# A change to a kernel

A Trainium2 kernel in raw Bass. Each change is traced through the code before it is run; then its result is given, and at the end why.

## The inputs

From the reference program:

~~~python
D_MODEL = 1024
BATCH = 1
SEQ = 512
DEPTH = 1
GRID_W = 64
CTX_LEN = 256
D_MIX = D_MODEL
GLA_WIDTH = D_MIX // 2
POOL_WIDTH = D_MIX - GLA_WIDTH
GLA_HEADS = 4
GLA_DV = GLA_WIDTH // GLA_HEADS
GLA_DK = GLA_DV // 2
GLA_QK = GLA_HEADS * GLA_DK
GATE_RANK = 16
GATE_NORMALIZER = 16.0
GLA_CHUNK = 64
POOL_GROUPS = 4
POOL_GC = POOL_WIDTH // POOL_GROUPS
POOL_WINDOWS = (2, 4, 8, 16)
N_EXPERTS = 32
TOP_K = 4
D_FF = D_MODEL
SWIGLU_LIMIT = 7.0
SWIGLU_ALPHA = 1.702
EXPERT_BLOCK = 128
N_MOD = 6
EPS = 1e-6
D_IN = 2 * GLA_QK + 2 * GLA_WIDTH + 2 * GATE_RANK + POOL_WIDTH
SPLIT_POINTS = (GLA_QK, 2 * GLA_QK, 2 * GLA_QK + GLA_WIDTH, 2 * GLA_QK + 2 * GLA_WIDTH,
                2 * GLA_QK + 2 * GLA_WIDTH + GATE_RANK, 2 * GLA_QK + 2 * GLA_WIDTH + 2 * GATE_RANK)
DEPTH_2 = 2
PLE_DIM = 256
ROPE_THETA = 10000.0
NORM_EPS = 1e-6
Q_BLOCK = 128
RET_WIDTH = D_MODEL // 2
RET_HEADS = 8
RET_HEAD_DIM = RET_WIDTH // RET_HEADS
RET_CHUNK = 128
S5_GROUP = 16
S5_STATE = 64
def setup_inputs(seed=0):
    out = dict(first_inputs(seed))
    for name, value in second_inputs(seed + 1).items():
        if name != "x":
            out[name + "_2"] = value
    return out
def setup_inputs(seed=0):
    import zlib
    import numpy as np
    out = dict(_drawn_inputs(seed))
    spreads = {}
    factors = {'gla_norm_w': 4.098, 'b_gu': 5.493, 'b_down': 6.488, 'diff_lambda_q1_2': 6.033}
    for name, (base, spread) in spreads.items():
        noise = np.random.default_rng([zlib.crc32(name.encode()), seed]).standard_normal(out[name].shape)
        drawn = base * np.exp(spread * noise) if base else spread * noise
        out[name] = __import__('jax').numpy.asarray(drawn.astype(out[name].dtype))
    for name, factor in factors.items():
        out[name] = (out[name] * factor).astype(out[name].dtype)
    return out
~~~

## The kernel

This version passes the check below. Parts that the changes do not touch are left out, as marked.

~~~python
import numpy as np
import concourse.bass as bass
from concourse import mybir
F32 = mybir.dt.float32
F32R = mybir.dt.float32r
BF16 = mybir.dt.bfloat16
I32 = mybir.dt.int32
U32 = mybir.dt.uint32
ALU = mybir.AluOpType
ACT = mybir.ActivationFunctionType
AX = mybir.AxisListType
EPS = 1e-6
NRING = 18
SLOT = 1024
NUNIT = 4
UNIT = 1024
ARENA = 24064
NBLK = 47
STOP = None
LAMBDA_INIT = 0.8 - 0.6 * float(np.exp(-0.3))
TWO_PI = 2.0 * float(np.pi)
def const_tables():
# ... lines 23 to 32 left out
    out["iota"] = np.tile(np.arange(128, dtype=f), (128, 1))
    out["tok"] = (p[:, None] + 128 * np.arange(4)[None, :]).astype(f)
    out["pmod"] = np.tile((p % 32).astype(f)[:, None], (1, 4))
# ... lines 36 to 83 left out
def table_offsets():
    t = const_tables()
    at, out = 0, {}
# ... lines 87 to 90 left out
class Queue:
# ... lines 92 to 97 left out
    def wait(self, *toks):
        for sem, val in toks:
            if val > self.seen.get(sem, 0):
                self.seen[sem] = val
                self.ops.append((0, sem, val))
    def do(self, fn, *toks, inc=True, chain=True):
        self.wait(*toks)
        if self.chained and chain:
            self.wait(self.now)
        if inc:
            self.n += 1
        self.ops.append((1, fn, inc))
        return self.now
    def dma(self, sem, counts, fn, *toks):
        self.wait(*toks)
        counts[sem] = counts.get(sem, 0) + 16
        self.ops.append((2, fn, sem))
# ... lines 115 to 130 left out
def build(nc, ins, out):
    TOFF, _ = table_offsets()
# ... lines 133 to 135 left out
    KC = sb("KC", [128, 256])
    COLS = sb("COLS", [128, 160])
    MOD = sb("MOD", [128, 96])
    SM = sb("SM", [128, 256])
    BPT = sb("BPT", [128, 1536])
    base = (nc.sbuf_base + 31) // 32 * 32
    ar = nc.alloc_sbuf_tensor_at("arena", [128, ARENA], F32, offset=base)
# ... lines 143 to 146 left out
    PB = [nc.alloc_psum_tensor(f"pb{i}", [128, 512], F32) for i in range(8)]
    hm_d = nc.dram_tensor("hm_scratch", (512, 1024), F32).ap()
    y_d = nc.dram_tensor("y_scratch", (NBLK * 128, 1024), F32).ap()
    ident = KC[:, 0:128]
    ones = KC[:, 128:256]
    def sem(name):
        return nc.alloc_semaphore(name)
    V = Queue(sem("s_dve"), True)
    A = Queue(sem("s_act"), True)
    G = Queue(sem("s_pool"), True)
    P = Queue(sem("s_pe"), False)
    S = Queue(sem("s_sp"), False)
# ... lines 159 to 163 left out
    def load(q, name, dst, src, *toks):
        if name not in s_small:
            s_small[name] = sem("s_" + name)
        return q.dma(s_small[name], counts, lambda e: e.dma_start(dst, src), *toks)
    def a(lo, n, shape=None):
        v = ar[:, lo:lo + n]
        if shape is not None:
            v = v.rearrange("p (a b) -> p a b", b=shape)
        return v
    def barrier():
        toks = [q.now for q in QS]
        for q in QS:
            q.wait(*[t for t in toks if t[1]])
# ... lines 177 to 187 left out
    class Stream:
# ... lines 189 to 220 left out
        def fetch(self):
            for w in self.pieces[self.raws:]:
# ... lines 223 to 229 left out
                w.tok = self.S.dma(sem_, self.counts, lambda e, d=dst, s_=src: e.dma_start(d, s_()), *old.free)
                self.raws += 1
        def convert(self):
            self.fetch()
            while self.conv_ok():
                u = self.units[self.conv_n]
                wait = [self.units[u.i - NUNIT].free] if u.i >= NUNIT else []
# ... lines 237 to 241 left out
                t = self.A.do(lambda e, h=h, raw=raw: e.activation(h, raw, ACT.Copy), u.w.tok, *wait, chain=False)
# ... lines 243 to 279 left out
    bfree = [[] for _ in range(8)]
    turn = [0]
    inuse = []
    jobs, slow = [], []
    def bank(held=()):
        while True:
            b = turn[0] % 8
            turn[0] += 1
            if b not in held and b not in inuse:
                return b
    def step():
        for some in (jobs, slow):
            while some:
                for _ in some[0]:
                    return
                some.pop(0)
    def finish_jobs():
        while jobs:
            step()
    def wsrc(w, rows, lo, n):
        return w[:, lo:lo + n].rearrange("(j p) n -> p j n", p=128)
    def mm(outp, lhsT, rhs, start, stop, *toks, inc=False):
        return P.do(lambda e: e.matmul(outp, lhsT, rhs, start=start, stop=stop, skip_group_check=True),
                    *toks, inc=inc)
    def tp(outp, in_, *toks, inc=False):
        k = in_.shape[0]
        return P.do(lambda e: e.transpose(outp, in_, ident[0:k, 0:k]), *toks, inc=inc)
    def vtt(o, x, y, op, *toks, q=None):
        return (q or V).do(lambda e: e.tensor_tensor(o, x, y, op), *toks)
    def vts(o, x, s1, s2, op0, op1, *toks, q=None):
        if op1 is None:
            return (q or V).do(lambda e: e.tensor_scalar(o, x, s1, None, op0), *toks)
        return (q or V).do(lambda e: e.tensor_scalar(o, x, s1, s2, op0, op1), *toks)
    def stt(o, x, s, y, op0, op1, *toks):
        return V.do(lambda e: e.scalar_tensor_tensor(out=o, in0=x, scalar=s, in1=y, op0=op0, op1=op1), *toks)
    def act(o, x, f, *toks, bias=None, scale=None, accum=None):
        kw = {}
        if bias is not None:
            kw["bias"] = bias
        if scale is not None:
            kw["scale"] = scale
        if accum is not None:
            kw["accum_out"] = accum
        return A.do(lambda e: e.activation(o, x, f, **kw), *toks)
    def copy(q, o, x, *toks):
        if q is A:
            return act(o, x, ACT.Copy, *toks)
        return q.do(lambda e: e.tensor_copy(o, x), *toks)
# ... lines 328 to 336 left out
    def dense(widths, x_fn, kt, evac, *toks, mode="fm", ntile=4, held=(), n=512):
        for c, width in enumerate(widths):
            nt = (width // 128) if mode == "fm" else ntile
            banks = [bank(held) for _ in range(nt)]
            inuse.extend(banks)
            k0 = 0
            while k0 < kt:
                u = W.unit()
                assert u.n == width, (u.n, width)
                g = u.kt
                last = k0 + g == kt
                for m in range(nt):
                    b = banks[m]
                    for k in range(g):
                        kk = k0 + k
                        st = kk == 0
                        tk = ([u.tok] if m == 0 and k == 0 else []) + (bfree[b] if st else [])
                        xt_ = []
                        if mode == "fm":
                            x = x_fn(kk)
                            t = mm3(PB[b][:, 0:n], (u.h[:, k, m * 128:(m + 1) * 128], u.l[:, k, m * 128:(m + 1) * 128]),
                                    x[0:2], st, last and k == g - 1, *tk, *toks, *x[2:], inc=(k == g - 1))
                        else:
                            x = x_fn(kk, m)
                            t = mm3(PB[b][:, 0:width], x[0:2], (u.h[:, k, :], u.l[:, k, :]), st,
                                    last and k == g - 1, *tk, *toks, *x[2:], inc=(k == g - 1))
                    if last:
                        evac(c, m, b, t)
                k0 += g
                W.done(u, P.now)
                if not last:
                    step()
            for b in banks:
                inuse.remove(b)
            step()
    def norm_stat(src, nk, T, sq, r, scale, *toks, mat=None, b=None):
        b = bank() if b is None else b
        m_ = ones if mat is None else mat
        pt = [None, None]
        for k in range(nk):
            w = [pt[k % 2]] if pt[k % 2] else []
            t = act(sq[k % 2][:, 0:T], src(k), ACT.Square, *w, *toks)
            pt[k % 2] = mm(PB[b][:, 0:T], m_, sq[k % 2][:, 0:T], k == 0, k == nk - 1, t,
                           *(bfree[b] if k == 0 else []), inc=True)
        t = vts(r, PB[b][:, 0:T], scale, EPS, ALU.mult, ALU.add, pt[(nk - 1) % 2], *toks)
        bfree[b] = [t]
        t = act(r, r, ACT.Sqrt, t)
        t = V.do(lambda e: e.reciprocal(r, r), t)
        return t
    def norm_apply(src, dst, nk, r_, gain, shift, *toks):
        for k in range(nk):
            t = stt(dst(k), src(k), gain(k), r_, ALU.mult, ALU.mult, *toks)
            if shift is not None:
                act(dst(k), dst(k), ACT.Identity, t, bias=shift(k))
# ... lines 391 to 411 left out
    def hk(k):
        return H[:, k * 512:(k + 1) * 512]
    I = ins
# ... lines 415 to 448 left out
    at = 0
# ... lines 450 to 473 left out
    at = 0
# ... lines 475 to 483 left out
        for t_ in range(4):
            t = tp(PB[b][:, t_ * 128:(t_ + 1) * 128], xt[:, t_, k * 128:(k + 1) * 128], tx, *bfree[b], inc=t_ == 3)
        q = V
        bfree[b] = [copy(q, hk(k), PB[b][:, :], t)]
    for k in range(8):
        b = bank()
        for t_ in range(2):
            t = tp(PB[b][:, t_ * 128:(t_ + 1) * 128], ct[:, t_, k * 128:(k + 1) * 128], tc, *bfree[b], inc=t_ == 1)
        q = V
        bfree[b] = [copy(q, HC[:, k, :], PB[b][:, 0:256], t)]
# ... lines 494 to 498 left out
    bfree[b] = [t_cols]
    barrier()
# ... lines 501 to 507 left out
    t_rx = norm_stat(hk, 8, 512, sq, rx, 1.0 / 1024)
    t_rc = norm_stat(lambda k: HC[:, k, :], 8, 256, sq, rc, 1.0 / 1024)
    mcol = MOD[:, :].rearrange("p (j s) -> p j s", s=2)
    tmod = [None, None]
    def ada(c, mr):
        b = bank()
        inuse.append(b)
        for k in range(8):
# ... lines 516 to 518 left out
            t = mm(PB[b][0:2, :], cc[:, k, :], wv[:, k % 2, :], k == 0, k == 7, w.tok, t_cc, *bfree[b], inc=k % 2 == 1)
# ... lines 520 to 523 left out
        inuse.remove(b)
        t = copy(A, mr, PB[b][0:2, :], t, *([tmod[0]] if tmod[0] else []))
        bfree[b] = [t]
        yield
        b = bank()
        for j in range(4):
            t = tp(PB[b][:, 2 * j:2 * j + 2], mr[:, j * 128:(j + 1) * 128], t, *bfree[b], inc=j == 3)
# ... lines 531 to 534 left out
        bfree[b] = [t]
        yield
    for c in range(4):
        jobs.append(ada(c, ar[0:2, 1024:1536]))
    finish_jobs()
    def M(i, k, s=0):
        return mcol[:, i * 8 + k, s:s + 1]
    gm = SM[:, 32:64].rearrange("p (a k) -> p a k", k=8)
    for s in range(2):
        vts(gm[:, s, :], mcol[:, 8:16, s], 1.0, None, ALU.add, None)
# ... lines 545 to 547 left out
    for k in range(8):
        tnx += norm_split(lambda _, k=k: hk(k), lambda _, k=k: HNh[:, k, 0:512], lambda _, k=k: HNl[:, k, 0:512], 1, rx,
                          lambda _, k=k: gm[:, 0, k:k + 1], lambda _, k=k: M(0, k, 0), ntmp, t_rx, V.now)
        tnc += norm_split(lambda _, k=k: HC[:, k, :], lambda _, k=k: HNh[:, k, 512:768],
                          lambda _, k=k: HNl[:, k, 512:768], 1, rc, lambda _, k=k: gm[:, 1, k:k + 1],
                          lambda _, k=k: M(0, k, 1), ntmp[1:], t_rc, V.now)
    ZB = a(23040, 1024)
    tz = G.do(lambda e: e.memset(ZB, 0.0))
    t_zero = load(G, "zero", y_d[4096:NBLK * 128, :].rearrange("(b p) d -> p b d", p=128),
# ... lines 557 to 560 left out
    MX = a(2560, 4096, 512)
    PT = a(4608, 2048, 512)
    VT = a(6656, 3072, 512)
    RX = ar[0:32, 9728:10496]
# ... lines 565 to 569 left out
    for u_ in range(4):
        u = W.unit()
        for m in range(4):
            for k in range(2):
                kk = 2 * u_ + k
                l_ = (u.h[:, k, m * 128:(m + 1) * 128], u.l[:, k, m * 128:(m + 1) * 128])
                t = mm3(PB[banks[m]][:, :], l_, xh(kk), kk == 0, kk == 7, u.tok, tnx[kk], *bfree[banks[m]], inc=k == 1)
# ... lines 577 to 583 left out
        W.done(u, P.now)
    for m in range(6):
        b = banks[m]
        dst = QX[:, m, :] if m < 2 else KX[:, m - 2, 0:512] if m < 4 else KX[:, m - 4, 512:768]
        bfree[b] = [copy(V if m % 2 else A, dst, PB[b][:, 0:dst.shape[-1]], P.now)]
    dense([512], xtok, 8,
          lambda c, m, b, t: bfree.__setitem__(b, [copy(V if m % 2 else A, VT[:, m, :], PB[b][:, :], t)]),
          mode="tm", ntile=6)
    dense([512], xh, 8,
          lambda c, m, b, t: bfree.__setitem__(b, [act(GX[:, m, :], PB[b][:, :], ACT.Silu, t)]))
    u = W.unit()
    for lo, n in ((0, 512), (512, 256)):
        b = bank()
        for k in range(8):
            t = mm3(PB[b][:, 0:n], (u.h[:, k, :], u.l[:, k, :]), (HNh[:, k, lo:lo + n], HNl[:, k, lo:lo + n]), k == 0,
                    k == 7, u.tok, *bfree[b], inc=k == 7)
        bfree[b] = [copy(V, RX[:, lo:lo + n], PB[b][0:32, 0:n], t)]
    W.done(u, P.now)
    dense([512], xtok, 8,
          lambda c, m, b, t: bfree.__setitem__(b, [copy(V if m % 2 else A, PT[:, m, :], PB[b][:, :], t)]),
          mode="tm", ntile=4)
    barrier()
    wp = a(18688, 512, 128)
    tw = load(A, "wpool", wp, I["w_pool"][0].rearrange("g c d -> c g d"))
    pl = a(10496, 2048, 512)
    for g in range(4):
        b = bank()
        for j in range(4):
# ... lines 612 to 614 left out
            t = mm(PB[b][:, :], PT[:, j, g * 128:(g + 1) * 128], pv[:, j % 2, :], j == 0, j == 3, w.tok, *bfree[b],
# ... lines 616 to 618 left out
        bfree[b] = [copy(A, pl[:, g, :], PB[b][:, :], t)]
    for g in range(4):
        b = bank()
        t = mm(PB[b][:, :], wp[:, g, :], pl[:, g, :], True, True, A.now, tw, *bfree[b], inc=True)
        bfree[b] = [vts(MX[:, 4 + g, :], PB[b][:, :], C("pscale", g), None, ALU.mult, None, t)]
    barrier()
    for c in range(4, 12):
        slow.append(ada(c, ar[0:2, 22272:22784]))
    BC = a(10496, 3072, 768)
    E1 = a(13568, 3072, 768)
    wg = ar[0:32, 16640:17152]
    tz = V.do(lambda e: e.memset(wg, 0.0))
    load(A, "wgk", wg[0:16, 0:256], I["w_gk_f"][0], tz)
    tg = load(A, "wgk", wg[16:32, 256:512], I["w_gk_b"][0])
    smask = a(17152, 768)
    tsm = load(A, "scan", smask, I["tabs"][:, TOFF["scan"][0]:TOFF["scan"][0] + 768])
    for c4 in range(4):
        for lo, n in ((0, 512), (512, 256)):
            b = bank()
            t = mm(PB[b][:, 0:n], wg[:, c4 * 128:(c4 + 1) * 128], RX[:, lo:lo + n], True, True, tg, *bfree[b], inc=True)
            t = vts(BC[:, c4, lo:lo + n], PB[b][:, 0:n], C("bgk", c4), None, ALU.add, None, t)
            bfree[b] = [t]
            act(E1[:, c4, lo:lo + n], BC[:, c4, lo:lo + n], ACT.Abs, t)
            step()
# ... lines 643 to 651 left out
        V.do(lambda e, s=src, d=dst: e.tensor_tensor_scan(d, smask, s, 0.0, ALU.mult, ALU.add), tsm)
    BC = E1
    barrier()
    AB = [a(10496, 512), a(11008, 512)]
    mk = a(11520, 1024, 512)
    tm1 = load(A, "mask", mk[:, 0, :], I["tabs"][:, TOFF["maskf"][0]:TOFF["maskf"][0] + 512])
    tm1 = load(A, "mask", mk[:, 1, :], I["tabs"][:, TOFF["maskb"][0]:TOFF["maskb"][0] + 512])
    dec = a(12544, 12)
    X0 = 16640
    KU = a(X0, 768)
    KUT = a(X0 + 768, 768, 128)
    ST = a(X0 + 1536, 2048, 256)
    QM, KM, QB = a(X0 + 3584, 512), a(X0 + 4096, 512), a(X0 + 4608, 512)
# ... lines 665 to 667 left out
    for ht in range(2):
        OB = [bank(), bank()]
        held = ()
        inuse.extend(OB)
        for d in range(2):
            barrier()
            step()
# ... lines 675 to 679 left out
            t1 = act(KU, KU, ACT.Exp, t, scale=1.0 / 16)
# ... lines 681 to 684 left out
            t2 = act(KM, QM, ACT.Exp, t, scale=-1.0 / 16)
            t3 = act(QM, QM, ACT.Exp, scale=1.0 / 16)
            t4 = act(QB, BC[:, cb, 0:512], ACT.Exp, scale=1.0 / 16)
            tku = vtt(KU, KU, KX[:, ht, :], ALU.mult, t1)
            tkm = vtt(KM, KM, KX[:, ht, 0:512], ALU.mult, t2)
            tqm = stt(QM, QM, 0.125, QX[:, ht, :], ALU.mult, ALU.mult, t3)
            tqb = stt(QB, QB, 0.125, QX[:, ht, :], ALU.mult, ALU.mult, t4)
            for j0, nj in ((0, 4), (4, 2)):
                b = bank(held)
                for j in range(nj):
                    t = tp(PB[b][:, j * 128:(j + 1) * 128], KU[:, (j0 + j) * 128:(j0 + j + 1) * 128], tku, *bfree[b],
# ... lines 696 to 699 left out
            step()
            for hl in range(2):
                b = bank(held)
                ps = slice(hl * 64, hl * 64 + 64)
                for j in range(4):
                    js = slice(j * 128, (j + 1) * 128)
                    t = mm(PB[b][:, js], KM[ps, js], QM[ps, js], j == 0, j == 3, tqm, tkm, *bfree[b], inc=j == 3)
# ... lines 707 to 710 left out
                for j in range(4):
                    js = slice(j * 128, (j + 1) * 128)
                    h4 = 2 * ht + hl
                    mm(PB[OB[hl]][:, js], VT[:, j, h4 * 128:(h4 + 1) * 128], AB[hl][:, js],
# ... lines 715 to 718 left out
            for i, n in enumerate(order):
                if i % 4 == 0:
                    ub = [bank(held), bank(held)]
                    for i2 in range(i, min(i + 4, len(order))):
# ... lines 723 to 726 left out
                        mm(PB[b][:, q2 * 256:q2 * 256 + 256], KUT[hh, n2 // 2, :],
                           VT[hh, n2 // 2, ht * 256:(ht + 1) * 256], q2 == 0, True, tkt, *bfree[b], inc=True)
                    tu = P.now
# ... lines 730 to 738 left out
                if i % 4 == 3:
                    step()
            ts = V.now
            for hl in range(2):
                ps = slice(hl * 64, hl * 64 + 64)
                for n in range(8):
                    ns = slice(n * 64, (n + 1) * 64)
                    t = mm(PB[OB[hl]][:, ns], ST[ps, n, hl * 128:(hl + 1) * 128], QB[ps, ns], False,
                           d == 1 and n == 7, ts, tqb, inc=n == 7)
        barrier()
        for b in OB:
            inuse.remove(b)
        held = tuple(OB)
        for hl in range(2):
            h4 = 2 * ht + hl
            ob = PB[OB[hl]][:, :]
            t = norm_stat(lambda k: ob, 1, 512, sqo, ro, 1.0 / 128, b=bank(held))
# ... lines 756 to 758 left out
    while slow:
        step()
    barrier()
    stat = {}
    def square(k, t):
        if k == 0:
            stat["b"], stat["pt"] = bank(), {}
            inuse.append(stat["b"])
        b, pt = stat["b"], stat["pt"]
        sq_ = a(21504 + (k % 2) * 512, 512)
        t = act(sq_, hk(k), ACT.Square, t, *([pt[k % 2]] if k >= 2 else []))
        yield
        for m in range(4):
# ... lines 772 to 777 stand in the diff
            if gcol is None:
                t = vtt(hk(kk), PB[b][:, :], hk(kk), ALU.add, t)
            else:
                t = stt(hk(kk), PB[b][:, :], gcol(kk), hk(kk), ALU.mult, ALU.add, t)
            bfree[b] = [t]
            if nxt:
                jobs.append(square(kk, t))
        return f
    def split_tiles(src, lo, nk=8):
        h_, l_ = r(lo, nk * 512, 512), r(lo + nk * 512, nk * 512, 512)
        toks = [split(h_[:, k, :], l_[:, k, :], src(k)) for k in range(nk)]
        return lambda k: (h_[:, k, :], l_[:, k, :], toks[k])
    barrier()
    BP = BPT[:, :].bitcast(BF16)
    def bias_parts():
        raw = ar[0:96, 14848:17920]
        part = ar[0:96, 17920:19456].bitcast(BF16)
        for j in range(3):
            load(A, "bias", raw[32 * j:32 * j + 32, 0:2048], I["b_gu"][0])
            tb = load(A, "bias", raw[32 * j:32 * j + 32, 2048:3072], I["b_down"][0])
        yield
        yield
        for j in range(3):
            t = copy(A, part, raw, tb, V.now)
            copy(A, BP[32 * j:32 * j + 32, :], part[32 * j:32 * j + 32, :])
            yield
            if j < 2:
                vtt(raw, raw, part, ALU.subtract, t)
# ... lines 806 to 812 stand in the diff
    def store_out(src):
        toks = []
        for t_ in range(4):
            ob_ = a(16384 + (t_ % 2) * 1024, 1024)
            for h in range(2):
                b = bank()
                for k in range(4):
                    t = tp(PB[b][:, k * 128:(k + 1) * 128], src(4 * h + k)[:, t_ * 128:(t_ + 1) * 128], V.now, A.now,
                           *bfree[b], inc=k == 3)
                prev = [toks[t_ - 2]] if t_ >= 2 else []
                bfree[b] = [copy(A if h else V, ob_[:, h * 512:(h + 1) * 512], PB[b][:, :], t, *prev)]
            toks.append(S.dma(s_out[t_ % 2], counts, lambda e, o=ob_, t_=t_: e.dma_start(
                out[0, t_ * 128:(t_ + 1) * 128, :], o), V.now, A.now))
        S.wait(*toks)
    s_out = [sem("s_out0"), sem("s_out1")]
    def emit_all():
        with nc.Block() as block:
# ... lines 830 to 833 left out
            def _(eng):
                P.emit(eng)
            @block.vector
            def _(eng):
                V.emit(eng)
            @block.scalar
            def _(eng):
                A.emit(eng)
            @block.gpsimd
            def _(eng):
                G.emit(eng)
    def tab2(name, at):
# ... lines 846 to 855 stand in the diff
        return
    HM = a(0, 4096, 512)
# ... lines 858 to 866 stand in the diff
    th = []
    for t_ in range(4):
# ... lines 869 to 896 stand in the diff
    MXI = a(o + 160, 32, 8).bitcast(U32)
    IDF = a(o + 192, 32, 8)
    ID4 = a(o + 224, 16, 4)
    SEL = a(o + 240, 128, 32)
    RK = a(o + 368, 128, 32)
    RBK = a(o + 496, 128, 32)
    OFF = a(o + 624, 128, 32)
    BLK = a(o + 752, 128, 32)
    CNT = a(o + 880, 32)
    NX = a(o + 912, 32)
# ... lines 907 to 916 left out
    RH = [a(o + 2956, NBLK), a(o + 3004, NBLK)]
    DF = a(o + 3056, 16)
    K0 = 20000
    IDXI = a(K0, NBLK).bitcast(I32)
    DEST = a(K0 + 48, 16).bitcast(I32)
    WTS = a(K0 + 64, 16)
    SI = a(K0 + 80, 32).bitcast(I32)
    IDC = a(K0 + 112, 1).bitcast(I32)
    SELB = a(K0 + 120, 16).bitcast(BF16)
    SELX = a(K0 + 136, 8).bitcast(BF16)
    SELJ = a(K0 + 144, 64).bitcast(BF16)
    t = copy(V, LG, LGp, t)
    bfree[bl] = [t]
    for t_ in range(4):
        V.do(lambda e, t_=t_: e.max(MXV[:, t_, :], LG[:, t_, :]))
        V.do(lambda e, t_=t_: e.max_index(MXI[:, t_, :], MXV[:, t_, :], LG[:, t_, :]))
    copy(V, IDF, MXI)
    copy(V, ID4, IDF[:, :, 0:4])
    W4 = WTS.rearrange("p (t k) -> p t k", k=4)
    t = vtt(W4, MXV[:, :, 0:4], MXV[:, :, 0:1].to_broadcast([128, 4, 4]), ALU.subtract)
    t = act(WTS, WTS, ACT.Exp, t)
    V.do(lambda e: e.tensor_reduce(SS, W4, AX.X, ALU.add), t)
    V.do(lambda e: e.reciprocal(SS, SS))
    vtt(W4, W4, SS.unsqueeze(2).to_broadcast([128, 4, 4]), ALU.mult)
    OH3 = OH.rearrange("p (i e) -> p i e", e=32)
    vtt(OH3, iota[:, 0:32].unsqueeze(1).to_broadcast([128, 16, 32]),
        a(o + 224, 16).unsqueeze(2).to_broadcast([128, 16, 32]), ALU.is_equal, *ttab)
    t = V.do(lambda e: e.tensor_reduce(SEL, OH.rearrange("p (t k e) -> p t e k", k=4, e=32), AX.X, ALU.add))
    b = bank()
    for t_ in range(4):
        mm(PB[b][:, t_ * 32:(t_ + 1) * 32], tri, SEL[:, t_, :], t_ == 0, t_ == 0, t, *bfree[b])
        for u_ in range(t_):
            mm(PB[b][:, t_ * 32:(t_ + 1) * 32], ones, SEL[:, u_, :], False, u_ == t_ - 1)
    for u_ in range(4):
        t = mm(PB[b][:, 128:160], ones, SEL[:, u_, :], False, u_ == 3, inc=u_ == 3)
    RKf, RBf, OFf, BKf, T1f = (a(o + 368, 128), a(o + 496, 128), a(o + 624, 128), a(o + 752, 128), a(o + 976, 128))
    copy(V, RKf, PB[b][:, 0:128], t)
    bfree[b] = [copy(V, CNT, PB[b][:, 128:160])]
    vts(NX, CNT, 128.5, None, ALU.is_gt, None)
    for lim in (256.5, 384.5):
        stt(NX, CNT, lim, NX, ALU.is_gt, ALU.add)
    V.do(lambda e: e.tensor_tensor_scan(XI, ones[:, 0:32], NX, 0.0, ALU.mult, ALU.add))
    vts(RBf, RKf, 127.5, None, ALU.is_gt, None)
# ... lines 960 to 963 left out
    vtt(NX, NX, iota[:, 0:32], ALU.subtract)
    vts(NX, NX, 31.0, None, ALU.add, None)
    vts(T1f, RBf, 0.5, None, ALU.is_gt, None)
    vtt(T1, T1, NX.unsqueeze(1).to_broadcast([128, 4, 32]), ALU.mult)
    vtt(T1f, T1f, RBf, ALU.add)
    vtt(BLK, T1, iota[:, 0:32].unsqueeze(1).to_broadcast([128, 4, 32]), ALU.add)
# ... lines 970 to 973 left out
        V.do(lambda e, tmp=tmp, res=res: e.tensor_reduce(res, tmp.rearrange("p (i e) -> p i e", e=32), AX.X, ALU.add))
    stt(DF, BK4, 128.0, OF4, ALU.mult, ALU.add)
    copy(V, DEST, DF)
    t = vtt(T2.rearrange("p (j e) -> p j e", e=32), iota[:, 0:16].unsqueeze(2).to_broadcast([128, 16, 32]),
            XI.unsqueeze(1).to_broadcast([128, 16, 32]), ALU.is_ge)
    V.do(lambda e: e.tensor_reduce(XE, T2.rearrange("p (j e) -> p j e", e=32), AX.X, ALU.add))
    vts(XE, XE, 31.0, None, ALU.min, None)
    copy(V, SI[:, 0:16], XE)
    t_si = copy(V, SI[:, 16:17], XI[:, 31:32])
    t_selb = copy(V, SELB, selc)
    vts(SELX, XE, pmod[:, 0:1], None, ALU.is_equal, None)
    b = bank()
    tp_ = [None, None]
    for i in range(16):
        w_ = [tp_[i % 2]] if tp_[i % 2] else []
        vts(LH[i % 2], iota, OF4[:, i:i + 1], None, ALU.is_equal, None, *w_)
        t = vts(RH[i % 2], iota[:, 0:NBLK], BK4[:, i:i + 1], tokc[:, i // 4:i // 4 + 1], ALU.is_equal, ALU.mult)
        tp_[i % 2] = mm(PB[b][:, 0:NBLK], LH[i % 2], RH[i % 2], i == 0, i == 15, t, *bfree[b], inc=True)
    t_idx = copy(V, IDXI, PB[b][:, 0:NBLK], tp_[1])
    bfree[b] = [t_idx]
    barrier()
# ... lines 995 to 1003 left out
    YB = [a(12288, 1024), a(13312, 1024)]
    s_g = [sem("s_g0"), sem("s_g1")]
    s_y = [sem("s_y0"), sem("s_y1")]
    class Block:
        def __init__(self, v, ac, p, w):
            self.V, self.A, self.P, self.W = v, ac, p, w
            self.bf = [[] for _ in range(8)]
        def halves(self, b, hi, lo, t, *toks):
            hf = hi.rearrange("p k c -> p (k c)")
            lf = lo.rearrange("p k c -> p (k c)")
            t1 = self.A.do(lambda e: e.activation(hf, PB[b][:, :], ACT.Copy), t, *toks)
            t2 = self.V.do(lambda e: e.tensor_tensor(lf, PB[b][:, :], hf.bitcast(F32), ALU.subtract), t1)
            self.bf[b] = [t2]
            return t2
        def xturn(self, i, tg_):
            out_ = []
            for h in range(2):
                for k in range(4):
                    kk = 4 * h + k
                    t = self.P.do(lambda e, h=h, k=k, kk=kk: e.transpose(
                        PB[h][:, k * 128:(k + 1) * 128], XG[i][:, kk * 128:(kk + 1) * 128], ident),
                        tg_, *self.bf[h], inc=k == 3)
                out_.append(self.halves(h, XTh[i][:, 4 * h:4 * h + 4, :], XTl[i][:, 4 * h:4 * h + 4, :], t))
            return out_
        def bias(self, b, lhs, c0, *toks):
            self.P.do(lambda e: e.matmul(PB[b][:, :], lhs, BP[0:96, c0:c0 + 512], start=True, stop=False,
                                         skip_group_check=True), *toks, *self.bf[b], inc=False)
        def run(self, i, txt, bias_lhs, tbias, mid, before, prev_store):
            V_, A_, P_ = self.V, self.A, self.P
            done, ta = [None, None], [None, None]
            def aturn(h):
                for k in range(4):
                    t = P_.do(lambda e, k=k: e.transpose(
                        PB[h][:, k * 128:(k + 1) * 128], AC[h][:, k * 128:(k + 1) * 128], ident),
                        done[h], *self.bf[h], inc=k == 3)
                ta[h] = self.halves(h, ATh[h], ATl[h], t)
            def down(h):
                for k in range(4):
                    u = self.W.unit()
                    for n in range(2):
                        ns = slice(n * 512, (n + 1) * 512)
                        t = mm3(PB[6 + n][:, :], (ATh[h][:, k, :], ATl[h][:, k, :]), (u.h[:, 0, ns], u.l[:, 0, ns]),
                                False, h == 1 and k == 3, ta[h], u.tok, inc=n == 1, q=P_)
                    self.W.done(u, t)
                return t
            def finish():
                t = down(1)
                for n in range(2):
                    t2 = A_.do(lambda e, n=n: e.activation(YB[i][:, n * 512:(n + 1) * 512], PB[6 + n][:, :], ACT.Copy),
                               t, *prev_store)
                    self.bf[6 + n] = [t2]
                return [t2]
            for h in range(2):
                for g in range(2):
                    b = 2 + 2 * h + g
                    self.bias(b, bias_lhs, g * 1024 + h * 512, tbias)
                    for u_ in range(4):
                        u = self.W.unit()
                        for k in range(2):
                            kk = 2 * u_ + k
                            t = mm3(PB[b][:, :], (XTh[i][:, kk, :], XTl[i][:, kk, :]), (u.h[:, k, :], u.l[:, k, :]),
                                    False, kk == 7, u.tok, *txt, inc=k == 1, q=P_)
# ... lines 1066 to 1091 left out
    def gather(q, cnt, i, idx, *toks):
        return q.dma(s_g[i], cnt, lambda e: e.indirect_dma_start(
            out=XG[i], out_offset=None, in_=hm_d, in_offset=bass.IndirectOffsetOnAxis(ap=idx, axis=0)), *toks)
    W.add(s_more, [14336 + 1024 * n for n in range(5)] + [20480 + 1024 * n for n in range(3)],
          *[q.now for q in QS], t_zero)
    stream = Block(V, A, P, W)
# ... lines 1098 to 1105 left out
    for e_ in range(32):
        i = e_ % 2
        nxt = [None]
        def mid():
            if e_ + 1 < 32:
                nxt[0] = stream.xturn(1 - i, tgs[1 - i])
                if e_ + 2 < 32:
                    tgs[i] = gather(G, counts, i, IDXI[:, e_ + 2:e_ + 3], P.now)
        before = None
# ... lines 1115 to 1122 left out
        bfree[b] = stream.bf[b]
    A.wait(*tstore[0], *tstore[1])
    for q in (S, V, G, P):
        q.wait(*tstore[0], *tstore[1])
    barrier()
    S.wait(*[q.now for q in QS])
    for q in (S, G):
        q.wait(t_zero)
# ... lines 1131 to 1147 left out
    tlg = L["g"].dma(s_lg, lc, lambda e: e.indirect_dma_start(
        out=XG[0], out_offset=None, in_=hm_d, in_offset=bass.IndirectOffsetOnAxis(ap=IDC, axis=0)), tic)
# ... lines 1150 to 1162 left out
    for q in L.values():
        for s_, n in per.items():
            q.ops.append((0, s_, n))
# ... lines 1166 to 1176 left out
    for q, key in ((S, "s"), (V, "v"), (A, "a"), (G, "g"), (P, "p")):
        q.ops.append((3, looped(key), None))
# ... lines 1179 to 1217 left out
    for t_ in range(4):
        ya = YA[t_ % 2]
        for k in range(4):
            i = t_ * 4 + k
# ... lines 1222 to 1224 left out
            if k == 0:
                t = vts(ya, RW[k], WTS[:, i:i + 1], None, ALU.mult, None, tg, *yfree[t_ % 2])
# ... lines 1227 to 1229 left out
        for h in range(2):
            b = bank()
            for k in range(4):
                kk = 4 * h + k
                tt_ = tp(PB[b][:, k * 128:(k + 1) * 128], ya[:, kk * 128:(kk + 1) * 128], t, *bfree[b], inc=k == 3)
            for k in range(4):
                kk = 4 * h + k
                hs = hk(kk)[:, t_ * 128:(t_ + 1) * 128]
                t3 = stt(hs, PB[b][:, k * 128:(k + 1) * 128], M(5, kk), hs, ALU.mult, ALU.add, tt_)
            bfree[b] = [t3]
        yfree[t_ % 2] = [P.now]
    S.wait(tg)
    W.fetch()
    barrier()
    if STOP == "moe":
        store_out(hk)
        emit_all()
        return
# ... lines 1248 to 1273 stand in the diff
                bfree[br_] = [t]
                if nxt:
                    jobs.append(square(k, t))
# ... lines 1277 to 1283 stand in the diff
        return HNh[:, k, :], HNl[:, k, :], hn_tok[k]
    def hn_tm(k, m):
        return HNh[:, k, m * 128:(m + 1) * 128], HNl[:, k, m * 128:(m + 1) * 128], hn_tok[k]
    norm(lambda k: C("nfin", k), True, True)
    def ev(dst, f=None, dve=None):
        def g(c, m, b, t):
            if f is not None:
                bfree[b] = [act(dst(c, m), PB[b][:, 0:dst(c, m).shape[-1]], f, t)]
            else:
                bfree[b] = [copy(V if m % 2 else A, dst(c, m), PB[b][:, 0:dst(c, m).shape[-1]], t)]
        return g
    trot = []
    rotc = {}
    for nm, at in (("cos", 0), ("sin", 512), ("rot", 1024)):
        o_, n_ = TOFF[nm]
        rotc[nm] = BPT[:, at:at + n_]
        trot.append(load(A, "t_" + nm, rotc[nm], I["tabs"][:, o_:o_ + n_]))
    rtmp = a(20480, 512)
    def rotated(dst):
        def job(x, t):
            b = bank()
            tm = mm(PB[b][:, :], rotc["rot"], x, True, True, t, *trot, *bfree[b], inc=True)
# ... lines 1306 to 1310 left out
        def g(c, m, b, t):
            t = copy(A, dst(c, m), PB[b][:, :], t)
            bfree[b] = [t]
            jobs.append(job(dst(c, m), t))
# ... lines 1315 to 1320 left out
    MX = a(14336, 4096, 512)
    U3 = a(18432, 2048, 512)
    f0 = 20992
    t_n = [V.now, A.now, P.now]
    lraw = ar[0:32, f0:f0 + 260]
    load(A, "s5p", lraw[:, 0:64], I["s5_lambda_re_2"][0], *t_n)
    load(A, "s5p", lraw[:, 64:128], I["s5_lambda_re_2"][0])
    load(A, "s5p", lraw[:, 128:192], I["s5_lambda_im_2"][0])
    load(A, "s5p", lraw[:, 192:256], I["s5_lambda_im_2"][0])
    dl = a(f0 + 260, 32)
    t_sp = load(A, "s5p", dl, I["s5_log_step_2"][0:1, :].to_broadcast([128, 32]))
    B0 = a(16384, 512, 16)
    BI = a(16896, 512, 16)
    for lo, dst, nm in ((0, B0, "s5_b_re_2"), (64, B0, "s5_b_im_2"), (64, BI, "s5_b_re_2"), (0, BI, "s5_b_im_2")):
        t_b = load(A, "s5b", dst[lo:lo + 64, :, :], I[nm][0].rearrange("g p c -> p g c"))
    cr = a(23244, 512, 128)
    for lo, nm in ((0, "s5_c_re_2"), (64, "s5_c_im_2")):
        t_c = load(A, "s5c", cr[:, :, lo:lo + 64], I[nm][0].rearrange("(j g) c p -> (g c) j p", g=8))
    jmT, t_jm = tab("jm", f0 + 300)
    b16, t_b16 = tab("b16", f0 + 428)
# ... lines 1341 to 1358 left out
    def sincos(x, s, c):
        ki = KI.bitcast(I32)
        vts(XX, x, 1.0 / TWO_PI, None, ALU.mult, None)
        copy(V, ki, XX)
        copy(V, XX, ki)
        vts(TA, x, 1.0, None, ALU.mult, None)
        for cst in (C1, C2, C3):
            stt(TA, XX, -cst, TA, ALU.mult, ALU.add)
        t = vts(TA, TA, 3.1415925, -3.1415925, ALU.min, ALU.max)
# ... lines 1368 to 1371 left out
        vts(c, TB, -2.0, 1.0, ALU.mult, ALU.add)
# ... lines 1373 to 1380 left out
    def s5_prep():
        yield
        b = bank()
        tp(PB[b][:, 0:32], lraw[:, 0:128], t_sp, *bfree[b])
        t = tp(PB[b][:, 32:64], lraw[:, 128:256], inc=True)
        copy(V, LR, PB[b][:, 0:32], t)
        bfree[b] = [copy(V, LI, PB[b][:, 32:64])]
# ... lines 1388 to 1392 left out
        vts(TH8, TH, 8.0, None, ALU.mult, None)
# ... lines 1394 to 1401 left out
        for i in range(2, 9):
            h1, h2 = i // 2, i - i // 2
            vtt(TA, sl(AR, h1), sl(AR, h2), ALU.mult)
            vtt(TB, sl(AI, h1), sl(AI, h2), ALU.mult)
            vtt(sl(AR, i), TA, TB, ALU.subtract)
            vtt(TA, sl(AR, h1), sl(AI, h2), ALU.mult)
            vtt(TB, sl(AI, h1), sl(AR, h2), ALU.mult)
# ... lines 1409 to 1414 left out
        V.do(lambda e: e.reciprocal(DD, DD))
        vts(XX, sl(AR, 1), -1.0, None, ALU.add, None)
# ... lines 1417 to 1425 left out
        vts(BI[0:64, :, :], BI[0:64, :, :], -1.0, None, ALU.mult, None, t_b)
# ... lines 1427 to 1436 left out
        for j in range(4):
            t = tp(PB[b][:, j * 128:(j + 1) * 128], cr[:, j, :], t_c, *bfree[b], inc=j == 3)
        t = copy(V, QA.rearrange("p g c -> p (g c)"), PB[b][:, :], t)
        bfree[b] = [t]
# ... lines 1441 to 1443 left out
        t = mm(PB[b][:, :], jmT, QA.rearrange("p g c -> p (g c)"), True, True, t, t_jm, *bfree[b], inc=True)
        bfree[b] = [copy(V, QI.rearrange("p g c -> p (g c)"), PB[b][:, :], t)]
# ... lines 1446 to 1449 left out
        for tau in range(8):
            q_ = QT[:, tau % 2].rearrange("p g c -> p (g c)")
            b = bank()
            for j in range(4):
                t = mm(PB[b][:, j * 128:(j + 1) * 128], PAf[:, j * 128:(j + 1) * 128], q_[:, j * 128:(j + 1) * 128],
# ... lines 1455 to 1459 left out
            if tau == 0:
                for j in range(4):
                    stt(KK[:, j, :], ident, C("s5d", j), KK[:, j, :], ALU.mult, ALU.add)
# ... lines 1463 to 1468 left out
        for g0 in range(0, 32, 4):
            b = bank()
            for g in range(4):
                t = tp(PB[b][:, g * 128:(g + 1) * 128], MG[:, (g0 + g) * 128:(g0 + g + 1) * 128], t_pm, *bfree[b],
# ... lines 1473 to 1476 left out
    slow.append(s5_prep())
    dense([512], hn, 8, rotated(lambda c, m: Q3[:, m, :]))
    dense([512], hn, 8, rotated(lambda c, m: K3[:, m, :]))
    dense([512], hn_tm, 8, ev(lambda c, m: V3[:, m, :]), mode="tm")
    dense([512], hn, 8, ev(lambda c, m: G3[:, m, :], ACT.Silu))
    dense([512], hn, 8, ev(lambda c, m: U3[:, m, :]))
    finish_jobs()
    barrier()
    DT, t4 = tab("dt", 6272)
    KD, t5 = tab("kdec", 7296)
    QD_, t6 = tab("qdec", 3200)
    CD, t7 = tab("cdec", 7936)
    B64, t8 = tab("b64", 7808)
# ... lines 1490 to 1493 left out
    barrier()
    for ch in range(3):
        b = bank()
        for pr in range(4):
            t = tp(PB[b][:, pr * 128:(pr + 1) * 128], K3[:, pr, ch * 128:(ch + 1) * 128], *bfree[b], inc=pr == 3)
        bfree[b] = [vtt(KT[:, ch, :], PB[b][:, :], KD, ALU.mult, t, t5)]
    RS = a(0, 1536).rearrange("p (c a e) -> p c a e", a=4, e=128)
    for ch in range(3):
        b = bank()
        for pr in range(4):
            t = mm(PB[b][:, pr * 128:(pr + 1) * 128], KT[:, ch, pr * 128:(pr + 1) * 128],
# ... lines 1505 to 1511 left out
        bfree[b] = [t]
# ... lines 1513 to 1517 left out
    def group_norm(pr, OT, t):
        b = bank()
        t = mm(PB[b][:, :], B64, OT, True, True, t, t8, *bfree[b], inc=True)
        yield
        t = stt(XC, PB[b][:, :], -1.0 / 64, OT, ALU.mult, ALU.add, t)
        bfree[b] = [t]
# ... lines 1524 to 1526 left out
        t = mm(PB[b][:, :], B64, SQ_, True, True, t, *bfree[b], inc=True)
        yield
        t = vts(OT, PB[b][:, :], 1.0 / 64, EPS, ALU.mult, ALU.add, t)
        bfree[b] = [t]
        t = act(OT, OT, ACT.Sqrt, t)
        yield
        V.do(lambda e: e.reciprocal(OT, OT), t)
# ... lines 1534 to 1536 left out
    for pr in range(4):
        ob = bank()
        inuse.append(ob)
        for hl in range(2):
# ... lines 1541 to 1543 left out
            for ch in range(4):
                cs = slice(ch * 128, (ch + 1) * 128)
                t = mm(PB[b][:, cs], K3[ps, pr, cs], Q3[ps, pr, cs], ch == 0, ch == 3, *bfree[b], inc=ch == 3)
            t = vtt(SMs[hl].rearrange("p (c t) -> p c t", t=128), PB[b][:, :].rearrange("p (c t) -> p c t", t=128),
                    DT[:, h * 128:(h + 1) * 128].unsqueeze(1).to_broadcast([128, 4, 128]), ALU.mult, t, t4,
# ... lines 1549 to 1562 left out
        bfree[ob] = [t]
# ... lines 1564 to 1567 left out
    barrier()
    inuse.extend(range(4))
    for b_ in range(4):
        P.wait(*bfree[b_])
# ... lines 1572 to 1581 left out
        bfree[b] = [copy(A, UN[:, :, s_, :], PB[b][0:64, :].rearrange("p (g c) -> p g c", c=16), t)]
# ... lines 1583 to 1589 left out
        bfree[b] = [copy(A, UG[:, g0:g0 + 8, :], PB[b][:, :].rearrange("p (g n) -> p g n", n=64), t)]
# ... lines 1591 to 1599 left out
        bfree[b] = [t]
        b = bank()
        t = mm(PB[b][:, :], jmT, VV[:, g0 * 64:(g0 + 8) * 64], True, True, t, *bfree[b], inc=True)
        bfree[b] = [copy(A, VI[:, g0 * 64:(g0 + 8) * 64], PB[b][:, :], t)]
    t_vi = A.now
    W.add(lent, [ARENA + 10240 + n * SLOT for n in range(8)], V.now, A.now, P.now)
    WR_, WI_ = a(6144, 2048, 64), a(8192, 2048, 64)
# ... lines 1607 to 1610 left out
    while m_ < 64:
        br_ = WR_[:, :, m_ - 1:m_].to_broadcast([128, 32, m_])
# ... lines 1613 to 1639 left out
        bfree[b] = [copy(A, ZI[:, g0 * 512:(g0 + 1) * 512], PB[b][:, :], t)]
# ... lines 1641 to 1654 left out
        bfree[b] = [copy(A if g0 % 8 else V, dst, src, t)]
# ... lines 1656 to 1663 left out
        bfree[j] = [t]
    del inuse[:]
    barrier()
# ... lines 1667 to 1670 left out
        bfree[b] = [t]
        vtt(MX[:, 4 + m, :], SS3[:, m, :], z, ALU.mult, t)
    dense([512], ss, 4, glu_ev)
    barrier()
    mx = split_tiles(lambda k: MX[:, k, :], 0)
# ... lines 1676 to 1700 left out
    def ple(l):
        norm(lambda k: C(f"ple{l}", k))
        pt = a(8192, 1024, 256)
# ... lines 1704 to 1724 left out
    if STOP == "mix0":
        barrier()
# ... lines 1727 to 1731 left out
    if STOP == "l0":
        barrier()
# ... lines 1734 to 1756 left out
        bfree[b] = [t]
# ... lines 1758 to 1767 left out
    barrier()
# ... lines 1769 to 1822 left out
        bfree[b] = [t_wt[u]]
# ... lines 1824 to 1836 left out
        bfree[ob] = [t]
# ... lines 1838 to 1840 left out
        bfree[ob] = [t]
# ... lines 1842 to 1863 left out
    if STOP == "mix1":
        barrier()
# ... lines 1866 to 1871 left out
    barrier()
# ... lines 1873 to 1897 left out
~~~

## The check

Each version is built for the chip and then run in the instruction-level simulator with its race detector on. The run must end, and the outputs must be finite and agree with the reference within bounds. A version can fail by a data race, a semaphore race, a deadlock, NaN or inf, wrong values, a read of memory that it has not written, or a refusal by the build. The simulator fills memory that was never written with NaN and refuses most reads of bytes that still belong to an earlier tile.

## Change 1, to the kernel above

~~~diff
--- before.py
+++ after.py
@@ -772,6 +772,27 @@
             pt[k % 2] = mm(PB[b][:, 2 * m:2 * m + 2], sq_[:, m * 128:(m + 1) * 128], ones[:, 0:2], k == 0 and m == 0,
                            k == 7, t, *(bfree[b] if k == 0 else []), inc=m == 3)
         yield
+    def roots():
+        finish_jobs()
+        if not stat:
+            for k in range(8):
+                jobs.append(square(k, V.now))
+            finish_jobs()
+        b = stat["b"]
+        inuse.remove(b)
+        rt, dg = SM[:, 80:88], a(22528, 512, 128)
+        t = vts(rt, PB[b][:, 0:8], 1.0 / 1024, EPS, ALU.mult, ALU.add, stat["pt"][1])
+        bfree[b] = [t]
+        stat.clear()
+        t = act(rt, rt, ACT.Sqrt, t)
+        V.do(lambda e: e.reciprocal(rt, rt), t)
+        br_ = bank()
+        inuse.append(br_)
+        for m in range(4):
+            t = vts(dg[:, m, :], ident, rt[:, 2 * m:2 * m + 1], None, ALU.mult, None)
+            t = mm(PB[br_][:, m * 128:(m + 1) * 128], ones, dg[:, m, :], m == 0, m == 3, t, *bfree[br_], inc=m == 3)
+        V.wait(t)
+        return br_
     def resid(gcol, nxt=False):
         def f(c, m, b, t):
             kk = c * 4 + m
@@ -806,7 +827,21 @@
                 yield
     slow.append(bias_parts())
     mx = split_tiles(lambda k: MX[:, k, :], 6656)
-    dense([512, 512], mx, 8, resid(lambda k: M(2, k)))
+    def tab(name, at, *toks, q=None):
+        o, n = TOFF[name]
+        v = a(at, n)
+        return v, load(q or A, "t_" + name, v, I["tabs"][:, o:o + n], *toks)
+    wr = a(4096, 256, 32)
+    br = ar[0:1, 4352:4384]
+    load(A, "router", wr, I["w_router"][0].rearrange("(j p) n -> p j n", p=128), V.now)
+    twr = load(A, "router", br, I["b_router"])
+    tri, t1 = tab("tri", 19456)
+    iota, t2 = tab("iota", 19584)
+    tokc, t3 = tab("tok", 19712)
+    pmod, t4 = tab("pmod", 19716)
+    selc, t5 = tab("sel", 19720)
+    ttab = [t1, t2, t3, t4, t5]
+    dense([512, 512], mx, 8, resid(lambda k: M(2, k), True))
     while slow:
         step()
     barrier()
@@ -846,10 +881,6 @@
         o, n = TOFF[name]
         v = a(at, n)
         return v, load(A, "u_" + name, v, I["tabs"][:, o:o + n])
-    def tab(name, at, *toks, q=None):
-        o, n = TOFF[name]
-        v = a(at, n)
-        return v, load(q or A, "t_" + name, v, I["tabs"][:, o:o + n], *toks)
     if STOP == "h1":
         store_out(hk)
         emit_all()
@@ -858,9 +889,17 @@
     gm2 = SM[:, 64:72]
     vts(gm2, mcol[:, 32:40, 0], 1.0, None, ALU.add, None)
     vtt(gm2, gm2, C("nmlp", 0, 8), ALU.mult)
-    rr = a(4608, 512)
-    t = norm_stat(hk, 8, 512, [a(5120, 512), a(5632, 512)], rr, 1.0 / 1024)
-    norm_apply(hk, lambda k: HM[:, k, :], 8, rr, lambda k: gm2[:, k:k + 1], lambda k: M(3, k), t)
+    br_ = roots()
+    norm_apply(hk, lambda k: HM[:, k, :], 8, PB[br_][:, :], lambda k: gm2[:, k:k + 1], lambda k: M(3, k))
+    bfree[br_] = [V.now]
+    inuse.remove(br_)
+    t_hm = [V.now, A.now]
+    bl = bank()
+    LGp = PB[bl][:, 0:128].rearrange("p (t e) -> p t e", e=32)
+    for t_ in range(4):
+        mm(LGp[:, t_, :], ones[0:1, :], br, t_ == 0, False, twr, *bfree[bl])
+        for k in range(8):
+            t = mm(LGp[:, t_, :], HM[:, k, t_ * 128:(t_ + 1) * 128], wr[:, k, :], False, k == 7, *t_hm, inc=k == 7)
     xs = [a(6144, 1024), a(7168, 1024)]
     s_hm = sem("s_hm")
     s_hm2 = sem("s_hm2")
@@ -869,28 +908,12 @@
         for h in range(2):
             b = bank()
             for k in range(4):
-                t = tp(PB[b][:, k * 128:(k + 1) * 128], HM[:, 4 * h + k, t_ * 128:(t_ + 1) * 128], V.now, A.now,
+                t_x = tp(PB[b][:, k * 128:(k + 1) * 128], HM[:, 4 * h + k, t_ * 128:(t_ + 1) * 128], *t_hm,
                        *bfree[b], inc=k == 3)
             prev = [th[t_ - 2]] if t_ >= 2 else []
-            bfree[b] = [copy(A if h else V, xs[t_ % 2][:, h * 512:(h + 1) * 512], PB[b][:, :], t, *prev)]
+            bfree[b] = [copy(A, xs[t_ % 2][:, h * 512:(h + 1) * 512], PB[b][:, :], t_x, *prev)]
         th.append(A.dma([s_hm, s_hm2][t_ % 2], counts, lambda e, t_=t_: e.dma_start(
-            hm_d[t_ * 128:(t_ + 1) * 128, :], xs[t_ % 2]), V.now, A.now))
-    wr = a(4096, 256, 32)
-    br = ar[0:1, 4352:4384]
-    load(A, "router", wr, I["w_router"][0].rearrange("(j p) n -> p j n", p=128), P.now)
-    twr = load(A, "router", br, I["b_router"])
-    tri, t1 = tab("tri", 8192)
-    iota, t2 = tab("iota", 8320)
-    tokc, t3 = tab("tok", 8448)
-    pmod, t4 = tab("pmod", 8452)
-    selc, t5 = tab("sel", 8460)
-    ttab = [t1, t2, t3, t4, t5]
-    bl = bank()
-    LGp = PB[bl][:, 0:128].rearrange("p (t e) -> p t e", e=32)
-    for t_ in range(4):
-        mm(LGp[:, t_, :], ones[0:1, :], br, t_ == 0, False, twr, *bfree[bl])
-        for k in range(8):
-            t = mm(LGp[:, t_, :], HM[:, k, t_ * 128:(t_ + 1) * 128], wr[:, k, :], False, k == 7, A.now, inc=k == 7)
+            hm_d[t_ * 128:(t_ + 1) * 128, :], xs[t_ % 2]), A.now))
     o = 8500
     LG = a(o, 128, 32)
     MXV = a(o + 128, 32, 8)
@@ -1248,26 +1271,8 @@
     HNh, HNl = r(0, 4096, 512), r(4096, 4096, 512)
     hn_tok = [None] * 8
     def norm(gain, to_h=False, nxt=False):
-        finish_jobs()
-        if not stat:
-            for k in range(8):
-                jobs.append(square(k, V.now))
-            finish_jobs()
-        b = stat["b"]
-        inuse.remove(b)
-        rt, dg = SM[:, 80:88], a(22528, 512, 128)
-        t = vts(rt, PB[b][:, 0:8], 1.0 / 1024, EPS, ALU.mult, ALU.add, stat["pt"][1])
-        bfree[b] = [t]
-        stat.clear()
-        t = act(rt, rt, ACT.Sqrt, t)
-        V.do(lambda e: e.reciprocal(rt, rt), t)
-        br_ = bank()
-        inuse.append(br_)
-        for m in range(4):
-            t = vts(dg[:, m, :], ident, rt[:, 2 * m:2 * m + 1], None, ALU.mult, None)
-            t = mm(PB[br_][:, m * 128:(m + 1) * 128], ones, dg[:, m, :], m == 0, m == 3, t, *bfree[br_], inc=m == 3)
+        br_ = roots()
         rr_ = PB[br_][:, :]
-        V.wait(t)
         if to_h:
             for k in range(8):
                 t = stt(hk(k), hk(k), gain(k), rr_, ALU.mult, ALU.mult)
@@ -1277,7 +1282,7 @@
                     step()
         else:
             hn_tok[:] = norm_split(hk, lambda k: HNh[:, k, :], lambda k: HNl[:, k, :], 8, rr_, gain, None,
-                                   [a(23040, 512), a(23552, 512)], t)
+                                   [a(23040, 512), a(23552, 512)])
             bfree[br_] = [V.now]
         inuse.remove(br_)
     def hn(k):
~~~

### Trace

1. Hunks in diff order.
 - `roots()` is new, lifted out of `norm`. It touches `stat`, `SM[:, 80:88]`, `dg` at 22528..23040, the square bank and a bank `br_`.
 - `tab` moves up. `wr` (4096..4352), `br` (4352..4384) and five tables (19456 on) load before the dense, and `resid` gets `nxt=True`.
 - The old `tab` goes.
 - `norm_stat` becomes `roots()`, and `norm_apply` reads `PB[br_]`. The router matmuls into `bl` move ahead of the transposes.
 - Transposes use `t_x` and `t_hm`, all evacuations go to A, and the DMA waits on `A.now`. The old router block is removed.
 - `norm` calls `roots()`, and `norm_split` loses its `t`.

2. Do the early loads hit live bytes? `MX = a(2560, 4096, 512)` spans 2560..6656, so `wr` and `br` land inside it. Its reader before the dense is `split_tiles(..., 6656)`, which writes 6656..14848. The `wr` load carries `V.now`, and `br` follows on the same A queue. The body of `split` is left out, but each tile returns one token that must cover both halves for `mm3`. If that token is V's, as in `halves`, `V.now` covers every read. The dense reads the split copy, not `MX`.

3. The tables: `tri` 19456..19584, `iota` 19584..19712, `tokc` 19712..19716, `pmod` 19716..19720, `selc` from 19720. `bias_parts` uses 14848..17920 and 17920..19456, so its end meets `tri` exactly. `K0` is 20000, and the later `W.add` slots cover 14336..19456 and 20480..23552. The tables sit in the gap. Earlier tenants such as `ST` (18176..20224) are behind the `barrier()` that precedes `BP`. The first V reader, the `OH3` compare, waits `*ttab`; `tri` is read by P after a V token that follows that wait. This placement holds.

4. Squares under the dense. `resid(..., True)` appends `square(kk, t)`. Dense column 0 holds four banks, and the last `step()` of that column starts square 0, which takes a bank and enters it in `inuse`. Column 1 then takes four others. `sq_` is 21504..22528, `dg` ends at 23040, and `ZB` begins at 23040. Only k=0, m=0 has start set. That clears the bits over the whole bank, so the other m columns overwrite at k=0 and accumulate afterwards, as the Trainium skill's page on PSUM describes for `first_mm`. Closed by `k == 0 and m == 0`.

5. Are all eight squares emitted before the statistic is read? With four steps per column, slow work remains after the dense, so `while slow: step()` drains jobs first. `finish_jobs()` in `roots` covers any remainder. `stat["pt"][1]` belongs to k=7 and is incremented at m=3. The first `vts` waits on it and frees the bank.

6. `roots` arithmetic: `rt[:, 2m]` holds the inverse root for 128 tokens along partitions. `dg[:, m, :]` is `ident` scaled by it, and `ones` times `dg` broadcasts each token's factor over all partitions. `V.wait(t)` orders later V reads of `PB[br_]`. The `stt` in `norm_apply` has `hk(k)` in SBUF and only one PSUM tensor, which the PSUM page permits. Any other uses of `SM[:, 80:88]` would be in lines not printed. The dropped `t` in `norm_split` was V's wait, and that wait stands on V already; its body is left out.

7. `t_hm = [V.now, A.now]` is taken after the last `act` on HM. Both queues are chained, so every HM tile is finished for matmuls and transposes. The DMA from `xs` waits `A.now`, and both halves are now written by A, so dropping `V.now` there loses nothing.

8. Now bank ownership of `bl`. The new order is `bl = bank()`, the router matmuls, then a loop of 4 tiles × 2 halves, each doing `b = bank()`. `bl` is never put in `inuse`, and `bfree[bl]` does not carry the LG copy's token until `bfree[bl] = [t]` after the LG copy. Does the rotation return to it? Let `bl` be bank T.
 - t_=0: T+1, T+2.
 - t_=1: T+3, T+4.
 - t_=2: T+5, T+6.
 - t_=3: T+7, then T+8, which is T mod 8.
 `roots` has removed both its banks from `inuse`. Any leftover entry would only shorten the cycle, so eight calls always reach T.

9. What orders that last group? The four transposes for t_=3, h=1 write columns 0..512 of `PB[bl]`, waiting on `*t_hm` and the stale `*bfree[b]`. Both predate the logits. On P they follow the router matmuls, so those writes are in order. The reader is `t = copy(V, LG, LGp, t)`. Here `t` is the router's last matmul token, because the transposes now bind `t_x`. V issues none of the evacuations any more, so the copy waits on the matmul token and V's own chain only. Does P wait for the copy anywhere before writing? P's waits in the loop are `t_hm` and older `bfree` tokens, none later than the `norm_apply` V token. Nothing orders V's read of columns 0..128 against P's transpose write to them.

10. Would values be spoiled? V can copy right after the router finishes, while P still has 28 transposes to run before the bank T group. The copy would then often win in time, and the logits could come out right. No semaphore makes it so. The PSUM page also says an engine pair on one bank and quadrant must be guarded, since the hardware does not arbitrate. A second consequence: A's copy out of `PB[bl]` is unordered with V's read as well, and `bfree[bl] = [t]` then discards A's token, so the bank's next user does not wait for A.

11. In the old order `bl` was taken after the transposes and read by the LG copy with no `bank()` call in between. The exposure comes from the move itself.

12. Weighing: the placements, the norm and the tables hold on the printed lines. The reuse of bank `bl` by the eighth transpose group, with neither `inuse` nor `bfree` protecting it, is unordered on every schedule. Wrong logits are only possible, and only if V lags. The forecast is that the race detector will report PE's transpose write against VectorE's logits read in that PSUM bank.

Verdict before the run: it fails with a data race (chance of passing: 4 in 100).

### Result

The version failed with a data race.

~~~text
PsumBankConflict: PSUM bank conflict (core 0): PE WRITE(pb4) and the earlier DVE READ(pb4) both use PSUM bank 4, partitions 0-31, and nothing orders them: the earlier instruction is DVE instruction #253 and engine PE is only synchronized with DVE instructions through #252.
Prior Instruction I-18149 : DVE TensorCopy wait:S[s_dve]>=252 out=[dt.float32@arena_49_set+8500:[[24064, 128], [1, 128]]] in=[dt.float32@pb4_set:[[512, 128], [1, 128]]]  update:S[s_dve]++1
Current Instruction I-3940 :  PE Matmult out=[dt.float32@pb4_set:[[512, 128], [1, 128]]] in=[dt.float32@KC_set:[[256, 128], [1, 128]], dt.float32@arena_49_set+2432:[[24064, 128], [1, 128]]] start_tensor_calc=True stop_tensor_calc=True is_transpose=True tile_size=(128, 128) tile_position=(0, 0) 
~~~

## Trying a fix

Steps 8 and 9 found it: `pb4` is `bl`, DVE #253 is the copy into `LG` at 8500, and the transpose reading offset 2432 is `t_=3, h=1, k=0`; PE knows DVE only through #252. The repair must keep `bl` reserved until that copy is recorded.

~~~diff
--- before.py
+++ after.py
@@ -896,4 +896,5 @@
     t_hm = [V.now, A.now]
     bl = bank()
+    inuse.append(bl)
     LGp = PB[bl][:, 0:128].rearrange("p (t e) -> p t e", e=32)
     for t_ in range(4):
@@ -951,4 +952,5 @@
     t = copy(V, LG, LGp, t)
     bfree[bl] = [t]
+    inuse.remove(bl)
     for t_ in range(4):
         V.do(lambda e, t_=t_: e.max(MXV[:, t_, :], LG[:, t_, :]))
~~~

`bank()` now skips `bl`, so the eighth transpose group takes the bank after it and waits for that bank's earlier evacuation through `bfree`. Only one bank is reserved, so seven remain. After the logits copy, `bfree[bl]` names its only outstanding reader and the bank is released. The remaining risk is a second fault in left-out lines, such as a later reader of the moved tables, or a placement the first race hid. Chance of passing: 88 in 100.

The patched version passed the check.

The pass agrees with the printed `bank()`, which skips every bank in `inuse`; the patched version was not run on a chip. The patch cures the fault, since the eighth group transposes into another bank. It adds no wait on the logits copy, gives up only one bank of the rotation over those lines, and keeps the whole change. The feared second fault in left-out lines did not show.

## Why change 1 failed

The deciding rule comes from the code and the message confirms it: `bank()` skips only `held` and `inuse`, and a token in `bfree` guards a bank only from the line that sets it. Before the change, no `bank()` call stood between `bl = bank()` and the logits copy.

A chip is exposed too. The Trainium skill's PSUM page says a TensorE write and a VectorE read in one bank and quadrant at once raise `PSUM_COLLISION` and spoil the read, and a late copy would read transposed HM as logits. Whether they meet in time was not run.

The trace in hindsight. The forecast was right, and steps 8 and 9 decided it. Step 8 misattributes one detail: `roots` removes only the square bank from `inuse` and leaves `br_` there, which the caller's `inuse.remove(br_)` takes out before `bl = bank()`, so the count stands.

Step 10 overreaches with "the bank's next user does not wait for A". The printed `bank()` calls after the copy take T+1 and T+2, then `barrier()` makes every queue in `QS` wait on `A.now`; left-out lines aside, the next user does wait. Its other half, ScalarE's copy unordered with VectorE's read, holds, and the patched version lacks it because the bank is no longer shared.

Step 2 rested on the left-out `split`, step 6 on possible unprinted uses of `SM` and the left-out `norm_split`. The patched version shares those placements and passed in the simulator.

To carry over. When a change moves a PSUM result's producer ahead of a loop that draws rotating banks, count the draws until its reader is emitted, and check that, before the rotation returns to it, the bank is reserved or carries the reader's token, or that its next writer is otherwise ordered after the reader.
